# A change to a kernel

A Trainium2 kernel in raw Bass. Each change is traced through the code before it is run; then its result is given, and at the end why.

## The inputs

From the reference program:

~~~python
D_MODEL = 1024
BATCH = 1
SEQ = 256
DEPTH = 2
N_MIXERS = 2
N_RET = (DEPTH + 1) // 2
N_LRU = DEPTH // 2
RET_HEADS = D_MODEL // 256
RET_DK = 256
RET_DV = 2 * RET_DK
RET_QK_W = RET_HEADS * RET_DK
RET_V_W = RET_HEADS * RET_DV
RET_CHUNK = 128
ROPE_BASE = 10000.0
LRU_WIDTH = 1536
LRU_BLOCK = 256
LRU_BLOCKS = LRU_WIDTH // LRU_BLOCK
LRU_CONV = 4
LRU_C = 8.0
D_FF = ((8 * D_MODEL // 3 + 255) // 256) * 256
NORM_EPS = 1e-6
DEPTH_2 = 1
GRID_W = 64
CTX_LEN = 256
D_SSD = D_MODEL
SSD_HEADDIM = 64
SSD_HEADS = D_SSD // SSD_HEADDIM
SSD_GROUPS = 4
SSD_HEADS_PER_GROUP = SSD_HEADS // SSD_GROUPS
SSD_STATE = 128
CONV_W = 5
CHUNK = 128
CONV_DIM = D_SSD + 2 * SSD_GROUPS * SSD_STATE
D_FOURIER = D_MODEL // 2
FOURIER_GROUPS = 4
FOURIER_CH = D_FOURIER // FOURIER_GROUPS
D_MIX = D_SSD + D_FOURIER
D_PROJ = D_SSD + CONV_DIM + 2 * SSD_HEADS + D_FOURIER
N_EXPERT_GROUPS = 4
EXPERTS_PER_GROUP = 8
N_EXPERTS = N_EXPERT_GROUPS * EXPERTS_PER_GROUP
TOP_K_INNER = 2
def setup_inputs(seed=0):
    out = dict(first_inputs(seed))
    for name, value in second_inputs(seed + 1).items():
        if name != "x":
            out[name + "_2"] = value
    return out
def setup_inputs(seed=0):
    import zlib
    import numpy as np
    out = dict(_drawn_inputs(seed))
    spreads = {}
    factors = {'lru_gate_b': 14.461,
     'ctx_2': 4.232,
     'norm1_2': 2.885,
     'conv_b_2': 8.0,
     'd_skip_2': 200.0,
     'ssd_norm_2': 3.546,
     'b_rg_2': 21.957,
     'b_re_2': 18.345,
     'norm2_2': 3.251}
    for name, (base, spread) in spreads.items():
        noise = np.random.default_rng([zlib.crc32(name.encode()), seed]).standard_normal(out[name].shape)
        drawn = base * np.exp(spread * noise) if base else spread * noise
        out[name] = jnp.asarray(drawn.astype(out[name].dtype))
    for name, factor in factors.items():
        out[name] = (out[name] * factor).astype(out[name].dtype)
    return out
~~~

## The kernel

This version passes the check below. Parts that the changes do not touch are left out, as marked.

~~~python
from contextlib import ExitStack
import numpy as np
import concourse.bass as bass
from concourse import mybir
F32 = mybir.dt.float32
F32R = mybir.dt.float32r
I32 = mybir.dt.int32
ALU = mybir.AluOpType
ACT = mybir.ActivationFunctionType
AX_X = mybir.AxisListType.X
P = 128
T = 256
# ... lines 13 to 18 left out
KL = LW // P
# ... lines 20 to 23 left out
SH, SP_, SG_, SN = 16, 64, 4, 128
KX, KB = D // P, SG_ * SN // P
CONV = 5
CPAD = CONV // 2
ND = 2 * SH
FG = 4
NG, NJ, FE = 4, 8, 512
NE = NG * NJ
# ... lines 32 to 81 left out
TILE, _seq = {}, []
# ... lines 83 to 124 left out
_tiles("state", SG_)
def head_order():
    yield "cb", 0
    yield "row", 0
    yield "row", 1
    for pair in range(SH // 2):
        if pair + 1 < SH // 2:
            if pair % 2:
                yield "cb", (pair + 1) // 2
            yield "row", 2 * pair + 2
            yield "row", 2 * pair + 3
# ... lines 136 to 142 left out
    TILE[_item] = _n
def two_blocks(nc, a, out):
    ctx = ExitStack()
    with ctx:
# ... lines 147 to 154 left out
        ps = ctx.enter_context(nc.psum_tensor("ps", [P, 8, 512], F32))
# ... lines 156 to 169 left out
        act2 = sb("act2", [P, 2, 512])
# ... lines 171 to 181 left out
        def cut(v, *dims):
            if len(dims) == 1:
                return v
            if len(dims) == 2:
                return v.rearrange("p (a b) -> p a b", b=dims[1])
            return v.rearrange("p (a b c) -> p a b c", b=dims[1], c=dims[2])
        def at(off, *dims, of=None):
            return cut((work if of is None else of)[:, off:off + int(np.prod(dims))], *dims)
# ... lines 190 to 219 left out
        hcat = cut(flat_hm, KD, 2 * T)
        pad3 = at(0, 3, 2, T + 2 * CPAD)
        conv2 = at(1024, 2, 2, T, of=flat_sq)
        wctx = act2[:, :, 0:T]
        ctxT = at(1560, KD, T)
        xs_lat, b_lat, c_lat = at(1560, KX, T), at(3608, KB, T), at(4632, KB, T)
        xs_tok, b_tok = at(5656, 4, D), at(9752, 2, KB * P)
        mix = at(10776, KX + FG, T)
        h0 = at(0, SG_, 512, of=flat_sq)
        dtx, dta, dtb, dtc = (flat_sq[0:ND, 512 * i:512 * i + 512] for i in range(4))
        scr = flat_cst[0:ND, 2048:2560]
        wfour = act2[:, :, T:2 * T]
        spec = at(2048, 2, T, of=flat_cst)
        elog, sneg, stot = small[0:ND, 161:162], small[0:ND, 160:161], small[0:ND, 162:163]
        tok6 = at(256, 6, ND, of=small)
        xw = cut(flat_hm, 4, D)
        decm = at(0, 4, 768, of=flat_hm)
        ce_at = [at(3072 + 512 * i, 512, of=flat_hm) for i in range(2)] + [at(512 * i, 512, of=flat_cst) for i in range(2)]
        xf, xb = xs_tok[:, 0:2, :], xs_tok[:, 2:4, :]
        cbx = at(0, 2, 2, 384)
        ysq = [at(9752, 512), at(10264, 512), at(2048, 512, of=flat_cst), at(0, 512, of=flat_sq)]
        ccs = cst[:, 0:256]
        clx, slx = at(256, 2, T, of=flat_cst), at(768, 2, T, of=flat_cst)
        smask = at(1280, 2, 384, of=flat_cst)
        zz = at(0, 2, 512)
        t_tok = cut(flat_hm[:, KD * T:2 * KD * T], 2, D)
        macc = SQ
        wroute = at(0, KD, NG + NE)
        logits = at(288, 2, NG + NE)
        posP, gateP = at(7360, NE // 2 + 1, 4), at(7428, NE // 2 + 1, 4)
        msk, gw, pos1 = at(512, 2, NE), at(576, 2, NE), at(640, 2, NE)
        rt = at(704, 24, 64)
        S2, SGb, SGt = at(2240, 2, T), at(2752, 2, T), at(3264, 2, T)
        xg = at(3776, KD, P)
        gs, hs, hT = at(4800, FE), at(5312, FE), at(6848, KE, P)
        yp = at(5824, D)
        slot_full = [sem(f"slot_full{i}") for i in range(RING)]
        x_in = [sem(f"x_in{j}") for j in range(4)]
        first_in = [sem(f"first_in{j}") for j in range(4)]
        slot_used = [sem(f"slot_used{i}") for i in range(RING)]
        bank_full = [sem(f"bank_full{i}") for i in range(ROT)]
        bank_read = [sem(f"bank_read{i}") for i in range(ROT)]
        s = {n: sem(n) for n in (
            "ld_vec", "rtok_full", "rtok_ready", "g_ready", "gate_hi", "gate_lo",  "ld_glob", "ld_ret", "ld_ssd", "ld_ctx", "ld_wdt", "ld_wfour", "ld_route",
            "ones_set", "csil_zero", "csil_ready", "w_hi_ready", "w_lo_ready", "chunk_used", "in_hi_ready", "in_lo_ready",
# ... lines 265 to 271 stand in the diff
        def bank(t):
            return ps[:, t % ROT, :]
        def await_room(pe, t):
            if t >= ROT:
                pe.wait_ge(bank_read[t % ROT], t // ROT)
        def await_full(eng, t):
            eng.wait_ge(bank_full[t % ROT], t // ROT + 1)
        def await_read(eng, t):
            eng.wait_ge(bank_read[t % ROT], t // ROT + 1)
        def chunks_by(name, j):
            first, count = CHUNK_AT[name]
            if name == "ret_v":
                return first + 4 * (j + 1) + 2
            if name == "ret_out" or name.startswith("ffn_out"):
                return min(first + -(-2 * (j + 1) * (KV if name == "ret_out" else KF) // BPC) + 2, CHUNKS)
            if name in OUTER and j < 4:
                return first + 10 + j // 2
            upto = first + 2 * (j + 1) + 2
            return min(upto, first + count) if name == "lru_y" else upto
        def await_unit(eng, u):
            if u:
                eng.wait_ge(slot_full[SLOT[u]], 16 * (TURN[u] + (SLOT[u] != 0)))
            else:
                for j in range(4):
                    eng.wait_ge(first_in[j], 16)
        def rstd_of(n):
            return act2[:, 0, 0:T] if n == 9 else rstd[:, :]
        NORMS = [("ret", 0), ("x", 0), ("ffn", 0), ("x", 1), ("lru", 0), ("x", 2), ("ffn", 1), ("x", 3), ("h", 0), ("h", 1),
                 ("h", 2), ("h", 3), ("h", 4)]
        def await_norm(eng, n):
            kind, i = NORMS[n]
            if kind == "ffn":
                await_read(eng, TILE[f"ffn_in{i}", KF - 1])
            elif kind == "ret":
                eng.wait_ge(s["rope_done"], 2 * HEADS)
            elif kind == "lru":
                eng.wait_ge(s["pool_ready"], KL)
            else:
                eng.wait_ge(s["h_ready"] if kind == "h" else s["x_ready"], KD * (i + 1))
        block = ctx.enter_context(nc.Block())
# ... lines 312 to 347 left out
                        early = 1 if n >= RING - 2 else 0
                        sp.wait_ge(slot_used[EXPERT_SLOT[n]], r * (EXPERT_UNITS // RING) + (DENSE_USES[EXPERT_SLOT[n]] + early))
                        load_expert(n, n)
                    expert_rest(r * (EXPERT_UNITS // RING))
            sp.wait_ge(s["h_ready"], KD * 5)
            sp.dma_start(out, H).then_inc(s["out_done"], 16)
            sp.wait_ge(s["out_done"], 16)
        @block.gpsimd
        def _(pool):
            for j in range(4):
                pool.wait_ge(first_in[j], 16)
            pool.dma_start(cst[:, :], a["ret_cst"]).then_inc(s["ld_ret"], 16)
            pool.dma_start(iota[:, :], a["glob"][:, 0:CAP]).then_inc(s["ld_glob"], 16)
            pool.dma_start(ident[:, :], a["glob"][:, CAP:CAP + P]).then_inc(s["ld_glob"], 16)
            pool.dma_start(upper[:, :], a["glob"][:, CAP + P:CAP + 2 * P]).then_inc(s["ld_glob"], 16)
            pool.dma_start(wdt[:, :, :], a["wdt"]).then_inc(s["ld_wdt"], 16)
            steps = [0]
            def settle(x):
                x.then_inc(s["pool_step"], 1)
                steps[0] += 1
                pool.wait_ge(s["pool_step"], steps[0])
            def sum_squares(i):
                for j in range(1, 4):
                    pool.wait_ge(s["sq_ready"], 4 * i + j + 1)
                    settle(pool.tensor_tensor(out=sq2[:, 0:2, :], in0=sq2[:, 0:2, :], in1=sq2[:, 2 * j:2 * j + 2, :],
                                              op=ALU.add))
                pool.tensor_tensor(out=sq2[:, 0, :], in0=sq2[:, 0, :], in1=sq2[:, 1, :], op=ALU.add).then_inc(
                    s["sum_ready"], 1)
            rstd2 = rstd[:, :].unsqueeze(1).to_broadcast([P, 2, T])
            sum_squares(0)
            sum_squares(1)
            sum_squares(2)
            pool.wait_ge(s["rstd_ready"], 5)
            for j in range(KL):
                await_read(pool, TILE["lru_u", j] if j < KL // 2 else TILE["lru_y", j - KL // 2])
                v = upad[:, 2 * j:2 * j + 2, LPAD:] if j < KL // 2 else gy[:, 2 * j - KL:2 * j - KL + 2, :]
                pool.tensor_tensor(out=v, in0=v, in1=rstd2, op=ALU.mult).then_inc(s["pool_ready"], 1)
            sum_squares(3)
            await_read(pool, TILE["ffn_out1", 3])
            pool.dma_start(cst[:, 0:2048], a["ssd_cst"]).then_inc(s["ld_ssd"], 16)
# ... lines 388 to 393 stand in the diff
        def _(pe):
            left = []
            def weights(name, i):
                u = UNIT_AT[name, i]
                await_unit(pe, u)
                if u:
                    left.append(slot_used[SLOT[u - 1]])
                return ring[SLOT[u]]
            def mm(o, l, r, start, stop, inc=None):
                i = pe.matmul(o, l, r, start=start, stop=stop)
                if left:
                    assert inc is None
                    i.then_inc(left.pop(), 1)
                elif inc is not None:
                    i.then_inc(inc, 1)
            def gemm(name, tile, mtiles, ktiles, src, ready=None, cols=T, per=2, first_block=0, first_tile=0):
                for m in range(mtiles):
                    t = TILE[tile, first_tile + m // per]
                    if m % per == 0:
                        await_room(pe, t)
                    for c in range(ktiles):
                        b = first_block + m * ktiles + c
                        if b % BPU == 0:
                            gemm.w = weights(name, b // BPU)
                        if m == 0 and ready is not None:
                            ready(c)
                        last = c == ktiles - 1 and (m % per == per - 1 or m == mtiles - 1)
                        mm(bank(t)[:, (m % per) * cols:(m % per + 1) * cols], gemm.w[:, (b % BPU) * P:(b % BPU + 1) * P],
                           src(c), c == 0, c == ktiles - 1, bank_full[t % ROT] if last else None)
            def input_split(i):
                return lambda c: pe.wait_ge(s["in_lo_ready"], KD * i + c + 1)
            behind = [False]
            def chunk_begin(n):
                pe.wait_ge(s["w_lo_ready"], n + 1)
                chunk_end()
                behind[0] = True
            def chunk_end():
                if behind[0]:
                    left.append(s["chunk_used"])
                behind[0] = False
# ... lines 434 to 482 left out
            def mod_cols(i):
                await_read(pe, TILE["mod", i])
                for m in range(4):
                    n = 2 * (4 * i + m)
                    mm(ps[:, MODB, n:n + 2], act2[:, i % 2, m * P:(m + 1) * P], col("fold", 0, 2), True, True,
# ... lines 488 to 550 left out
            def values(h):
                await_read(pe, TILE[f"s{h}", 0])
                await_read(pe, TILE["v", 2 * h + 1])
# ... lines 554 to 559 left out
            def turn_head(h):
                for tau in range(2):
                    t = TILE[f"t{h}", tau]
                    await_room(pe, t)
                    await_read(pe, TILE[f"o{h}", tau])
# ... lines 565 to 646 left out
            def dft_in(g):
                t = TILE["dft", 3 * g]
                await_room(pe, t)
                if g == 0:
                    await_read(pe, TILE["ssd_f", 1])
# ... lines 652 to 654 left out
            def dft_tokens(g):
                t = TILE["dft", 3 * g + 1]
                await_room(pe, t)
                await_read(pe, TILE["dft", 3 * g])
# ... lines 659 to 662 left out
            def dft_out(g):
                t = TILE["dft", 3 * g + 2]
                await_room(pe, t)
                await_read(pe, TILE["dft", 3 * g + 1])
# ... lines 667 to 679 left out
            pe.wait_ge(s["dt_ready"], 1)
# ... lines 681 to 694 left out
            gate_tile(3)
            dft_out(2)
            dft_out(3)
            pe.wait_ge(s["xw_ready"], 4)
            await_read(pe, TILE["turn", KX + KB - 1])
            await_read(pe, TILE["turn", KX + KB - 2])
            for g in range(SG_):
                t = TILE["state", g]
                await_room(pe, t)
                for d in range(2):
                    for tau in range(2):
                        mm(bank(t)[:, d * 256:(d + 1) * 256], b_tok[:, tau, g * P:(g + 1) * P],
                           xw[:, 2 * d + tau, g * 256:(g + 1) * 256], tau == 0, tau == 1,
                           bank_full[t % ROT] if d == 1 and tau == 1 else None)
            def y_sums(j):
                pe.wait_ge(s["sq_ready"], 4 * 6 + j + 1)
                for c in range(2):
                    mm(ps[:, STAT, 0:T], ones[:, :], ysq[j][:, c * T:(c + 1) * T], j == 0 and c == 0, j == 3 and c == 1,
                       s["stats_full"] if j == 3 and c == 1 else None)
            pe.wait_ge(s["wt_ready"], KX + 2 * KB)
            for kind, i in head_order():
                if kind == "cb":
                    t = TILE["cb", i]
                    await_room(pe, t)
                    for j in range(2):
                        mm(bank(t)[:, j * T:(j + 1) * T], b_lat[:, i, j * P:(j + 1) * P], c_lat[:, i, :], True, True,
                           bank_full[t % ROT] if j == 1 else None)
                elif kind == "row":
                    t = TILE["row", i]
                    await_room(pe, t)
                    for d in range(2):
                        n = d * SH + i
                        mm(bank(t)[:, d * T:(d + 1) * T], ident[0:ND, n:n + 1].to_broadcast([ND, P]), a_lat[:, :], True,
                           True, bank_full[t % ROT] if d == 1 else None)
                else:
                    t = TILE["y", i]
                    await_room(pe, t)
                    if i == 0:
                        pe.wait_ge(s["xd_ready"], 4)
# ... lines 734 to 739 stand in the diff
                            head = slice(h * SP_, (h + 1) * SP_)
                            dm, state_of = decm[:, h % 4, :], h0[:, h // 4, :]
                            x, cols, y = (
                                (xf[:, 0, head], slice(0, T), dm[:, 0:T]),
                                (xb[:, 0, head], slice(0, P), dm[:, T:T + P]),
                                (xf[:, 1, head], slice(P, T), dm[:, 384:384 + P]),
                                (xb[:, 1, head], slice(0, T), dm[:, 384 + P:768]),
                                (state_of[:, lo:lo + SP_], slice(0, T), ce_at[h % 4][:, 0:T]),
                                (state_of[:, 256 + lo:256 + lo + SP_], slice(0, T), ce_at[h % 4][:, T:2 * T]))[part]
                            mm(bank(t)[rows, cols], x, y, part == 0, part == 5,
                               bank_full[t % ROT] if part == 5 and h % 2 else None)
                    if i % 2 and i > 1:
                        y_sums(i // 2 - 1)
            for j in range(4):
                await_room(pe, TILE["mix_out", j])
            for b in range(KD * (KX + FG)):
                c, m = (KX + b // KD, b % KD) if b < KD * FG else ((b - KD * FG) % KX, (b - KD * FG) // KX)
                t = TILE["mix_out", m // 2]
                if b % BPU == 0:
                    w = weights("mix_out", b // BPU)
                if b == KD * FG:
                    y_sums(3)
                if m == 0:
                    if c < KX:
                        pe.wait_ge(s["h_ready"], KD * 2 + c + 1)
                    else:
                        await_read(pe, TILE["dft", 3 * (c - KX) + 2])
                last = c == KX - 1 and m % 2 == 1
                mm(bank(t)[:, m % 2 * T:(m % 2 + 1) * T], w[:, b % BPU * P:(b % BPU + 1) * P], mix[:, c, :],
                   c == KX and m % 2 == 0, last, bank_full[t % ROT] if last else None)
            left.append(slot_used[SLOT[DENSE - 1]])
            norm_sums(squares_of_input(7))
            pe.wait_ge(s["ld_route"], 16)
            pe.wait_ge(s["h_ready"], KD * 4)
            t = TILE["route", 0]
            for tau in range(2):
                for half in range(2):
                    tt = TILE["t_tok", 2 * tau + half]
                    await_room(pe, tt)
# ... lines 779 to 792 left out
            for j in range(4):
                await_read(pe, TILE["t_tok", j])
# ... lines 795 to 858 left out
        def _(act):
            steps = [0]
            def fn(o, i, f, inc=None, **kw):
                x = act.activation(o, i, f, **kw)
                if inc is not None:
                    x.then_inc(inc, 1)
                return x
# ... lines 866 to 869 left out
            def read(t, o, f=ACT.Copy, cols=512, **kw):
                await_full(act, t)
# ... lines 872 to 878 left out
            def inv_rms(n):
# ... lines 880 to 882 left out
                settle(fn(lnb[:, :], ps[:, STAT, 0:T], ACT.Ln, scale=1.0 / D, bias=col("eps")))
                fn(rstd_of(n), lnb[:, :], ACT.Exp, s["rstd_ready"], scale=-0.5)
            def modulated(k, dst, gain, shift):
                for c in range(KD):
                    act.wait_ge(s["scaled_ready"], KD * k + c + 1)
                    fn(dst(c), dst(c), ACT.Identity, s["h_ready"], scale=gain(c), bias=shift(c))
            def next_input(i, name, units):
# ... lines 890 to 892 left out
                for j in range(4):
                    for c in (2 * j, 2 * j + 1):
# ... lines 895 to 898 left out
                        fn(in_hi[:, c, :], X[:, c, :], ACT.Identity, s["in_hi_ready"], scale=col("norm_g", 2 * i * KD + c))
# ... lines 900 to 908 left out
            def mod_read(i):
                if i >= 2:
                    act.wait_ge(s["mod_full"], i - 1)
                read(TILE["mod", i], act2[:, i % 2, :])
            def mixer_out(name, before=None):
                for j in range(4):
# ... lines 915 to 917 left out
                    await_full(act, t)
# ... lines 919 to 942 left out
            fn(csil[:, :, 0:2], cut(col("c", 0, 2 * KD), KD, 2), ACT.Silu, s["csil_ready"])
            for j in range(8):
                weights_hi(chunks_by("ret_g", j))
                await_read(act, TILE["g", j])
                fn(pairs(sg, j), pairs(sg, j), ACT.Silu, s["g_ready"])
            for j in range(8):
                h, tau = divmod(j, 2)
                weights_hi(chunks_by("ret_v", h))
                if j == 0:
                    act.wait_ge(s["rtok_ready"], 1)
                    act.wait_ge(s["lsp_dve"], 1)
                    fn(lsp[:, 0, :], lsp[:, 0, :], ACT.Exp, s["lsp_act"], scale=-1.0)
# ... lines 955 to 957 left out
                read(TILE["v", j], v[:, tau, h * DV:(h + 1) * DV], ACT.Identity, scale=rtok[:, tau:tau + 1])
# ... lines 959 to 962 left out
            def gate_hi(h):
                for tau in range(2):
                    await_read(act, TILE[f"t{h}", tau])
                    part = slice(tau * P, (tau + 1) * P)
                    fn(sg_hi[:, 4 * h:4 * h + 4, part], sg[:, 4 * h:4 * h + 4, part], ACT.Copy, s["gate_hi"])
            def deviation(h):
                for j in (2 * h, 2 * h + 1):
                    act.wait_ge(s["omv_ready"], j + 1)
                    fn(osd[:, j:j + 1], omv[:, j, 1:2], ACT.Sqrt, s["osd_ready"], bias=col("eps"))
# ... lines 972 to 976 left out
            def ffn(layer):
                for j in range(KF // 2):
                    weights_hi(chunks_by(f"ffn_in{layer}", 2 * j))
                    await_read(act, TILE[f"ffn_in{layer}", 2 * j])
                    fn(act2[:, j % 2, :], act2[:, j % 2, :], ACT.Silu, s["silu_ready"])
# ... lines 982 to 985 left out
            for j in range(KL // 2):
                t = TILE["lru_u", j]
                weights_hi(chunks_by("lru_u", j))
                await_full(act, t)
                fn(upad[:, 2 * j:2 * j + 2, LPAD:], cut(bank(t), 2, T), ACT.Copy, bank_read[t % ROT])
# ... lines 991 to 999 left out
            for n in range(KL // 2):
                for gate in range(2):
                    t = TILE["lru_gate", 2 * n + gate]
                    await_full(act, t)
                    for m in range(2):
                        i = 2 * n + m
                        o = (r_tiles(i) if gate == 0 else li[:, i:i + 1, :]).rearrange("p a b -> p (a b)")
                        fn(o, bank(t)[:, m * T:(m + 1) * T], ACT.Sigmoid, bank_read[t % ROT] if m == 1 else None,
                           bias=col("lgate_b", gate * KL + i))
            act.wait_ge(s["lsp_dve"], 3)
            await_read(act, TILE["lru_gate", KL - 1])
            await_read(act, TILE["lru_gate", KL - 2])
            for n in range(3):
                for i in range(4 * n, 4 * n + 4):
                    fn(la[:, i, :], r_tiles(i)[:, 0, :], ACT.Exp, s["a_ready"] if i % 4 == 3 else None,
                       scale=nsp8[:, i:i + 1])
# ... lines 1016 to 1019 left out
                for i in range(4 * n, 4 * n + 4):
                    fn(r_tiles(i)[:, 0, :], r_tiles(i)[:, 0, :], ACT.Tanh, s["th_ready"] if i % 4 == 3 else None,
                       scale=sp8[:, i:i + 1])
# ... lines 1023 to 1042 left out
            def padded(m):
                t = TILE["ssd_in", m]
                await_full(act, t)
                if m >= 3:
                    act.wait_ge(s["conv_ready"], m - 2)
                if m < KX + KB:
                    fn(pad3[:, m % 3, :, CPAD:CPAD + T], cut(bank(t), 2, T), ACT.Copy, bank_read[t % ROT])
                else:
                    fn(pad3[:, m % 3, 1, CPAD:CPAD + T], bank(t)[:, 0:T], ACT.Copy, bank_read[t % ROT])
            def silu_tile(m):
                act.wait_ge(s["conv_ready"], m + 1)
                o = xs_lat[:, m, :] if m < KX else b_lat[:, m - KX, :] if m < KX + KB else c_lat[:, m - KX - KB, :]
# ... lines 1055 to 1057 left out
            def turned_tile(m):
                t = TILE["turn", m]
                await_full(act, t)
                if m < KX:
                    fn(xs_tok[:, :, m * P:(m + 1) * P], cut(bank(t), 4, P), ACT.Copy, bank_read[t % ROT])
                else:
                    g = m - KX
                    fn(b_tok[:, :, g * P:(g + 1) * P], cut(bank(t)[:, 0:T], 2, P), ACT.Copy, bank_read[t % ROT])
# ... lines 1066 to 1077 left out
            act.wait_ge(s["dt_dve"], 1)
            fn(dtb, dtb, ACT.Exp, s["dt_act"], scale=-1.0)
            fn(elog, col("a_log", rows=ND), ACT.Exp, s["dt_act"])
            act.wait_ge(s["dt_dve"], 2)
            fn(dta, dtc, ACT.Ln, s["dt_act"])
            for j in range(2):
                read(TILE["ssd_f", j], pairs(mix, 4 + j))
            act.wait_ge(s["dt_dve"], 3)
            fn(dtc[:, 0:T], dtc[:, 0:T], ACT.Exp, s["dt_act"])
            def gate_tile(j):
                read(TILE["ssd_z", j], pairs(mix, j), ACT.Silu)
            def y_square(j):
                act.wait_ge(s["y_ready"], 2 * j + 2)
                fn(ysq[j], pairs(xs_lat, j), ACT.Square, s["sq_ready"])
            def dft_in(g):
                read(TILE["dft", 3 * g], zz[:, g % 2, :])
            def dft_tokens(g):
                read(TILE["dft", 3 * g + 1], spec[:, g % 2, :], cols=T)
            def dft_out(g):
                read(TILE["dft", 3 * g + 2], mix[:, KX + g, :], cols=T)
            act.wait_ge(s["conv_ready"], KX + 2 * KB)
            gate_tile(0)
            dft_in(0)
            dft_in(1)
            gate_tile(1)
            act.wait_ge(s["dt_ready"], 1)
            dft_tokens(0)
            dft_tokens(1)
            dft_in(2)
            dft_in(3)
            gate_tile(2)
            dft_out(0)
            dft_out(1)
            dft_tokens(2)
            dft_tokens(3)
            gate_tile(3)
            dft_out(2)
            dft_out(3)
            for g in range(SG_):
                read(TILE["state", g], h0[:, g, :])
            await_read(act, TILE["dt_tok", 0])
            for h in range(SH):
                t = TILE["row", h]
                await_full(act, t)
# ... lines 1122 to 1137 stand in the diff
            inv_rms(10)
            squares(X, lambda j: await_read(act, TILE["mix_out", j]))
            inv_rms(11)
            modulated(2, lambda c: H[:, c, :], lambda c: coef[:, 2, c:c + 1], lambda c: mod[:, 3 * KD + c, 0:1])
            for tau in range(2):
                for half in range(2):
                    read(TILE["t_tok", 2 * tau + half], t_tok[:, tau, half * 512:(half + 1) * 512])
            act.wait_ge(s["exp_arg"], 1)
            fn(rt[:, 1, 0:8], rt[:, 0, 0:8], ACT.Exp, s["exp_ready"])
            act.wait_ge(s["exp_arg"], 2)
            fn(rt[:, 14, 0:2], rt[:, 13, 0:2], ACT.Exp, s["exp_ready"])
            act.wait_ge(s["route_ready"], 1)
            n_rounds = act.value_load(rounds[0:1, 0:1], min_val=1, max_val=T // CAP)
            def gathered(count):
                act.wait_ge(s["gath_full"], count)
                for half in range(2):
                    fn(xg[:, 4 * half:4 * half + 4, :].rearrange("p a b -> p (a b)"), ps[:, 2 + half, :], ACT.Copy,
                       s["xg_ready"])
            gathered(1)
            with act.Fori(0, n_rounds) as r:
                with act.Fori(0, EXPERT_UNITS // BODY) as b:
                    for par in range(2):
                        pair = r * (NE // 2) + b * 2 + par
                        act.wait_ge(s["gu_full"], pair * 2 + 1)
                        fn(gs, ps[:, 0, :], ACT.Silu, s["gs_ready"])
                        act.wait_ge(s["ht_full"], pair + 1)
                        fn(hT[:, :, :].rearrange("p a b -> p (a b)"), ps[:, 0, :], ACT.Copy, s["ht_ready"])
                        gathered(pair + 2)
                        act.wait_ge(s["y_full"], pair + 1)
                        fn(yp, ps[:, 4:6, :].rearrange("p a b -> p (a b)"), ACT.Copy, s["yp_ready"])
            squares(X, x_after(4))
            inv_rms(12)
        @block.vector
        def _(dve):
            steps = [0]
            def settle(x):
                x.then_inc(s["dve_step"], 1)
                steps[0] += 1
                dve.wait_ge(s["dve_step"], steps[0])
            def tt(o, x, y, op, inc=None):
                i = dve.tensor_tensor(out=o, in0=x, in1=y, op=op)
                if inc is not None:
                    i.then_inc(inc, 1)
                return i
            def ts(o, x, s1, op0, s2=None, op1=None, inc=None):
                i = dve.tensor_scalar(o, x, s1, s2, op0, op1) if op1 is not None else dve.tensor_scalar(o, x, s1, None, op0)
                if inc is not None:
                    i.then_inc(inc, 1)
                return i
            def stt(o, x, sc, y, op0, op1, inc=None):
                i = dve.scalar_tensor_tensor(out=o, in0=x, scalar=sc, in1=y, op0=op0, op1=op1)
                if inc is not None:
                    i.then_inc(inc, 1)
                return i
            MUL, ADD, SUB, MAX, EQ = ALU.mult, ALU.add, ALU.subtract, ALU.max, ALU.is_equal
            def log1p_end(e, w, l, x, o):
                settle(ts(w, w, 1.0, SUB))
# ... lines 1195 to 1202 left out
            def weights_lo(upto):
                for n in range(chunk[0], upto):
                    u, lo = CHUNK_UNIT[n]
                    dve.wait_ge(s["w_hi_ready"], n + 1)
                    tt(part_lo(n)[:, :], ring[SLOT[u]][:, lo:lo + CHUNK], part_hi(n)[:, :].bitcast(F32), SUB,
# ... lines 1208 to 1216 left out
            rstd2 = rstd[:, :].unsqueeze(1).to_broadcast([P, 2, T])
# ... lines 1218 to 1223 left out
            def remainder(i, c):
                dve.wait_ge(s["in_hi_ready"], KD * i + c + 1)
                stt(in_lo[:, c, :], X[:, c, :], gain_of(2 * i)(c), in_hi[:, c, :].bitcast(F32), MUL, SUB, s["in_lo_ready"])
# ... lines 1227 to 1252 left out
            for j in range(8):
# ... lines 1254 to 1256 left out
                await_full(dve, t)
                tt(sg[:, 2 * j:2 * j + 2, :], cut(bank(t), 2, T), rstd2, MUL, bank_read[t % ROT])
            dve.wait_ge(s["rtok_full"], 1)
            ts(rtok, ps[:, STAT, T:T + 2], 1.0 / P, MUL, inc=s["rtok_ready"])
            weights_lo(chunks_by("ret_v", 0))
            dve.wait_ge(s["lsp_act"], 1)
            ts(lsp[:, 1, :], lsp[:, 0, :], 1.0, ADD, inc=s["lsp_dve"])
            weights_lo(chunks_by("ret_v", 1))
            dve.wait_ge(s["lsp_act"], 2)
            settle(ts(nsp8, ap, -1.0, MUL))
            log1p_end(lsp[:, 0, :], lsp[:, 1, :], lsp[:, 2, :], nsp8, sp8)
            settle(ts(sp8, sp8, 8.0, MUL))
            ts(nsp8, sp8, -1.0, MUL, inc=s["lsp_dve"])
            weights_lo(chunks_by("ret_v", 2))
            dve.wait_ge(s["ld_ret"], 16)
            tt(cut(rcos, 2, T), cut(rcos, 2, T), rstd2, MUL)
            settle(tt(cut(rsin, 2, T), cut(rsin, 2, T), rstd2, MUL))
            weights_lo(chunks_by("ret_v", 3))
            for kind, dst in (("q", q), ("k", k)):
                for h in range(HEADS):
                    t = TILE[kind, h]
                    weights_lo(chunks_by(f"ret_{kind}", h))
                    await_full(dve, t)
# ... lines 1280 to 1283 left out
                    await_read(dve, t)
                    tt(dst[:, 2 * h, :], rope_tmp[:, 0, 0:T], rope_tmp[:, 1, T:2 * T], SUB)
                    tt(dst[:, 2 * h + 1, :], rope_tmp[:, 0, T:2 * T], rope_tmp[:, 1, 0:T], ADD, s["rope_done"])
            def decayed(h):
                t = TILE[f"s{h}", 0]
                await_full(dve, t)
                tt(sT[:, h % 2, :], bank(t)[:, 0:384], decay[:, h, :], MUL, bank_read[t % ROT])
            def head_norm(h):
                for tau in range(2):
                    j, t = 2 * h + tau, TILE[f"o{h}", tau]
                    await_full(dve, t)
                    settle(dve.bn_stats(ost[:, j, :], bank(t)))
                    dve.bn_aggr(omv[:, j, :], ost[:, j, :]).then_inc(s["omv_ready"], 1)
                for tau in range(2):
# ... lines 1298 to 1300 left out
                    ts(on[:, j % 4, :], bank(t), omv[:, j, 0:1], SUB, ors[:, j:j + 1], MUL, bank_read[t % ROT])
            def gated(h):
                for tau in range(2):
                    t = TILE[f"t{h}", tau]
                    await_full(dve, t)
# ... lines 1306 to 1308 left out
                    tt(g4, g4, cut(bank(t), 4, P), MUL, bank_read[t % ROT])
            def gate_lo(h):
                for tau in range(2):
# ... lines 1312 to 1314 left out
                    tt(lo, sg[:, 4 * h:4 * h + 4, tau * P:(tau + 1) * P], hi.bitcast(F32), SUB, s["gate_lo"])
# ... lines 1316 to 1321 left out
            def ffn(layer):
                for j in range(KF // 2):
                    tg, tu = TILE[f"ffn_in{layer}", 2 * j], TILE[f"ffn_in{layer}", 2 * j + 1]
                    hid, hi = cut(act2[:, j % 2, :], 2, T), hid_hi[:, 2 * j:2 * j + 2, :]
# ... lines 1326 to 1329 left out
                    await_full(dve, tg)
                    tt(hid, cut(bank(tg), 2, T), rstd2, MUL, bank_read[tg % ROT])
                    weights_lo(chunks_by(f"ffn_in{layer}", 2 * j + 1))
                    await_full(dve, tu)
                    tt(scaled_up, cut(bank(tu), 2, T), rstd2, MUL, bank_read[tu % ROT])
                    await_read(dve, tu)
# ... lines 1336 to 1338 left out
                    tt(hid_lo[:, 2 * j:2 * j + 2, :], hid, hi.bitcast(F32), SUB, s["hid_ready"])
# ... lines 1340 to 1344 left out
            for i in range(KL):
# ... lines 1346 to 1348 left out
                settle(ts(uc[:, i, :], upad[:, i, 0:T], wk[0], MUL, col("lconv_b", i), ADD))
# ... lines 1350 to 1356 left out
            await_read(dve, TILE["lru_gate", KL - 1])
# ... lines 1358 to 1382 left out
            bm = col("b_mod", 0, 6 * KD).unsqueeze(2).to_broadcast([P, 6 * KD, 2])
# ... lines 1384 to 1392 left out
            def conv(m):
                lo = 0 if m < KX + KB else 1
                await_read(dve, TILE["ssd_in", m])
# ... lines 1396 to 1399 left out
                settle(ts(o, src[0], col("conv_w", m), MUL, col("conv_b", m), ADD))
# ... lines 1401 to 1408 left out
            await_full(dve, t)
            ts(dtx, bank(t)[0:ND, :], col("dt_bias", rows=ND), ADD, inc=bank_read[t % ROT])
            for m in range(KX + KB, KX + 2 * KB):
                conv(m)
            await_read(dve, t)
            dve.wait_ge(s["wt_ready"], KX + 2 * KB)
            stt(dtb, dtx, -1.0, dtx, MUL, MAX, s["dt_dve"])
            dve.wait_ge(s["dt_act"], 2)
            ts(dtc, dtb, 1.0, ADD, inc=s["dt_dve"])
            dve.wait_ge(s["dt_act"], 3)
            log1p_end(dtb, dtc, dta, dtx, scr)
            settle(ts(sneg, elog, -1.0, MUL))
            dve.memset(dtb, 1.0)
            settle(ts(dta, scr, sneg, MUL))
            for half in range(2):
# ... lines 1424 to 1427 left out
                if half == 0:
                    ts(stot, fw[:, T - 1:T], 1.0, MUL)
                settle(dve.tensor_tensor_scan(dtx[:, 0:T][:, ::-1], dtb[:, 0:T], dta[:, lo:hi][:, ::-1], 0.0, MUL, ADD))
                settle(ts(dst, fw, col("forward", rows=ND), MUL))
                settle(stt(dst, dtx[:, 0:T], col("backward", rows=ND), dst, MUL, ADD))
            ts(dtc[:, 0:T], dtc[:, 0:T], stot, SUB, -1.0, MUL, inc=s["dt_dve"])
            dve.wait_ge(s["dt_act"], 4)
            tt(dtx[:, 0:T], dtc[:, 0:T], scr[:, 0:T], MUL)
            ts(dtx[:, T:2 * T], scr[:, T:2 * T], 1.0, MUL, inc=s["dt_ready"])
            t = TILE["dt_tok", 0]
            await_full(dve, t)
            dve.tensor_copy(tok6[:, :, :].rearrange("p a b -> p (a b)"), bank(t)[:, 0:6 * ND]).then_inc(bank_read[t % ROT], 1)
            await_read(dve, t)
            for m in range(KX):
                await_read(dve, TILE["turn", m])
            await_full(dve, TILE["ssd_z", 3])
            for d in range(2):
                for tau in range(2):
                    w16 = tok6[:, 4 + tau, d * SH:(d + 1) * SH].unsqueeze(2).to_broadcast([P, SH, SP_])
                    tt(cut(xw[:, 2 * d + tau, :], SH, SP_), cut(xs_tok[:, tau, :], SH, SP_), w16, MUL, s["xw_ready"])
            dve.wait_ge(s["xw_ready"], 4)
            for d, x in ((0, xf), (1, xb)):
                for tau in range(2):
                    w16 = tok6[:, 2 + tau, d * SH:(d + 1) * SH].unsqueeze(2).to_broadcast([P, SH, SP_])
                    tt(cut(x[:, tau, :], SH, SP_), cut(xb[:, tau, :], SH, SP_), w16, MUL, s["xd_ready"])
            def y_out(pair):
                t = TILE["y", pair]
                await_full(dve, t)
                yx = xs_lat[:, pair, :]
                stt(yx, yx, col("d_skip", pair), bank(t)[:, 0:T], MUL, ADD, bank_read[t % ROT])
                await_read(dve, t)
                if pair == 0:
                    for j in range(4):
                        await_read(dve, TILE["ssd_z", j])
                tt(yx, yx, mix[:, pair, :], MUL, s["y_ready"])
            def masked(g):
                t = TILE["cb", g]
                await_full(dve, t)
                if g >= 2:
                    dve.wait_ge(s["m_ready"], 4 * (g - 1))
                bk, o = bank(t), cbx[:, g % 2]
                tt(o[:, 0, 0:T], bk[:, 0:T], smask[:, 0, 0:T], MUL)
# ... lines 1470 to 1489 stand in the diff
                dm = decm[:, h % 4, :]
                tt(dm, dm, cbx[:, h // 4 % 2].rearrange("p a b -> p (a b)"), MUL, s["m_ready"])
                if h % 2 == 0 and h >= 4:
                    y_out(h // 2 - 2)
            y_out(KX - 2)
            y_out(KX - 1)
            normed(10, lambda c: xs_lat[:, c, :], lambda c: mix[:, c, :], lambda c: col("ssd_norm", c))
            for j in range(4):
                t = TILE["mix_out", j]
                await_full(dve, t)
                for m in range(2):
                    c = 2 * j + m
                    stt(X[:, c, :], bank(t)[:, m * T:(m + 1) * T], mod[:, 2 * KD + c, 0:1], X[:, c, :], MUL, ADD,
                        bank_read[t % ROT] if m == 1 else None)
            normed(11, lambda c: X[:, c, :], lambda c: H[:, c, :])
            dve.memset(macc[:, :, :], 0.0)
            dve.memset(yp, 0.0).then_inc(s["yp_ready"], 1)
            dve.memset(SGt[:, 0, :], 0.0).then_inc(s["sc_free"], 1)
            dve.memset(SGt[:, 1, :], 0.0).then_inc(s["sc_free"], 1)
            t = TILE["route", 0]
            await_full(dve, t)
            bias = col("b_route", 0, NG + NE).unsqueeze(1).to_broadcast([P, 2, NG + NE])
            tt(logits[:, :, :], cut(bank(t)[:, 0:128], 2, 64)[:, :, 0:NG + NE], bias, ADD, bank_read[t % ROT])
            await_read(dve, t)
            def wide(x, n):
                return x.unsqueeze(2).to_broadcast([P, 2, n])
            def reduce(o, x, op):
                return dve.tensor_reduce(o, x, AX_X, op)
            def first_max(o, x, top, tmp, n):
                settle(reduce(top, x, MAX))
                settle(tt(o, x, wide(top, n), EQ))
                settle(tt(o, o, col("desc", NJ - n, n).unsqueeze(1).to_broadcast([P, 2, n]), MUL))
                settle(reduce(tmp, o, MAX))
                settle(tt(o, o, wide(tmp, n), EQ))
            def r2(i):
                return rt[:, i, 0:2]
            def r2n(i, n):
                return cut(rt[:, i, 0:2 * n], 2, n)
            lg = logits[:, :, 0:NG]
            top, tmp, og = r2(2), r2(3), r2n(4, NG)
            first_max(og, lg, top, tmp, NG)
            tt(r2n(0, NG), lg, wide(top, NG), SUB, s["exp_arg"])
            pick = rt[:, 16, 0:64].rearrange("p (t j g) -> p t j g", t=2, g=NG)
            le = logits[:, :, NG:NG + NE].rearrange("p t (g j) -> p t j g", g=NG)
            for tau in range(2):
                i = tt(pick[:, tau], le[:, tau], og[:, tau:tau + 1, :].to_broadcast([P, NJ, NG]), MUL)
# ... lines 1536 to 1543 left out
            tt(r2(13), r2(10), r2(9), SUB, s["exp_arg"])
            settle(tt(r2n(11, NJ), o1, o2, ADD))
            for tau in range(2):
                i = tt(cut(msk[:, tau, :], NG, NJ), og[:, tau, :].unsqueeze(2).to_broadcast([P, NG, NJ]),
                       r2n(11, NJ)[:, tau:tau + 1, :].to_broadcast([P, NG, NJ]), MUL,
# ... lines 1549 to 1551 left out
            settle(ts(r2(15), r2(14), 1.0, ADD))
# ... lines 1553 to 1558 left out
            for tau in range(2):
                i = tt(cut(gw[:, tau, :], NG, NJ), og[:, tau, :].unsqueeze(2).to_broadcast([P, NG, NJ]),
                       r2n(21, NJ)[:, tau:tau + 1, :].to_broadcast([P, NG, NJ]), MUL)
            settle(i)
            t = TILE["route", 1]
            await_full(dve, t)
            dve.wait_ge(s["msk_ready"], 1)
            settle(stt(pos1[:, :, :], cut(bank(t)[:, 0:2 * NE], 2, NE), 1.0, msk[:, :, :], ADD, MUL))
            pP = posP[:, 0:NE // 2, :].rearrange("p a (t e) -> p t a e", t=2)
            gP = gateP[:, 0:NE // 2, :].rearrange("p a (t e) -> p t a e", t=2)
            for tau in range(2):
                ts(pP[:, tau], cut(pos1[:, tau, :], NE // 2, 2), 1.0, SUB)
                i = ts(gP[:, tau], cut(gw[:, tau, :], NE // 2, 2), 1.0, MUL)
            settle(i)
            ts(posP[:, NE // 2, :], posP[:, 0, :], float(CAP), SUB)
            settle(dve.tensor_copy(gateP[:, NE // 2, :], gateP[:, 0, :]))
            settle(reduce(rt[:, 22, 0:1], bank(t)[:, 2 * NE:3 * NE], MAX))
            settle(ts(rt[:, 22, 1:2], rt[:, 22, 0:1], float(CAP), ALU.is_gt, 1.0, ADD))
# ... lines 1577 to 1580 left out
            ts(rt[:, 23, 0:1], rt[:, 22, 0:1], 1.0, MUL, inc=s["moe_init"])
            n_rounds = dve.value_load(rounds[0:1, 0:1], min_val=1, max_val=T // CAP)
            iota4 = iota[:, :].unsqueeze(1).to_broadcast([P, 4, CAP])
            def scatter_add(use0, n0):
                for part in range(4):
                    dve.wait_ge(s["sc_full"], use0 + (n0 + part + 1))
                    m2 = macc[:, 2 * part:2 * part + 2, :]
                    tt(m2, m2, cut(ps[:, 6 + (n0 + part) % 2, :], 2, T), ADD, s["sc_free"])
            def select(lo, par, count):
                pc = posP.rearrange("p a b -> p (a b)")[:, bass.ds(lo, 4)].unsqueeze(2).to_broadcast([P, 4, CAP])
                gc = gateP.rearrange("p a b -> p (a b)")[:, bass.ds(lo, 4)].unsqueeze(2).to_broadcast([P, 4, CAP])
                tt(cut(S2[:, par, :], 4, CAP), iota4, pc, EQ, s["eq_ready"])
                dve.wait_ge(s["eq_ready"], count)
                tt(cut(SGb[:, par, :], 4, CAP), cut(S2[:, par, :], 4, CAP), gc, MUL, s["sel_ready"])
            select(0, 0, 1)
            with dve.Fori(0, n_rounds) as r:
# ... lines 1597 to 1608 left out
                ts(posP.rearrange("p a b -> p (a b)"), posP.rearrange("p a b -> p (a b)"), float(CAP), SUB,
                   inc=s["moe_init"])
# ... lines 1611 to 1672 left out
def _layout(i):
# ... lines 1674 to 1686 left out
    c0 = b0 + SG_ * SN
    t0 = c0 + SG_ * SN
# ... lines 1689 to 1730 left out
    put("forward", np.ones((SH, 1), np.float32), SH)
    put("backward", (np.arange(ND) >= SH).astype(np.float32)[:, None], ND)
# ... lines 1733 to 1750 left out
~~~

## The check

Each version is built for the chip and then run in the instruction-level simulator with its race detector on. The run must end, and the outputs must be finite and agree with the reference within bounds. A version can fail by a data race, a semaphore race, a deadlock, NaN or inf, wrong values, a read of memory that it has not written, or a refusal by the build. The simulator fills memory that was never written with NaN and refuses most reads of bytes that still belong to an earlier tile. The race detector takes semaphore waits and drains, with what follows from them, as order. Queue order serves between TensorE's matmuls and transposes, except in the row-tile case below; on another engine it does not order a compute instruction's write after an earlier compute instruction's read, whatever the distance. It also counts as data races, when nothing orders them, two engines on one PSUM bank and 32-partition quadrant, reads included; two matmuls from different row tiles of one tiling mode into one bank and quadrant; and two Pool instructions in which different Q7 cores both read or both write the same 16 partitions, the cores being counted from each operand's start partition. A wait on an engine's compute instruction covers its earlier compute instructions. Most reads of SBUF or PSUM bytes last written under another tensor's name are refused, padding included.

## Change 1, to the kernel above

~~~diff
--- before.py
+++ after.py
@@ -265,7 +265,7 @@
             "sq_ready", "osq_ready", "sum_ready", "silu_ready", "hid_ready", "gy_ready", "pool_ready", "pool_step", "stats_full", "rstd_ready", "scaled_ready", "h_ready", "x_ready", "rope_done",
             "on_ready", "omv_ready", "osd_ready", "pads_zero", "uc_ready", "lsp_dve", "lsp_act", "a_ready",
             "th_ready", "lsq_arg", "lsq_ready", "go_ready", "mod_full", "mod_ready", "conv_ready", "wt_ready",
-            "dt_dve", "dt_act", "dt_ready", "xw_ready", "xd_ready", "rl_ready", "ce_ready", "dec_ready",
+            "dt_dve", "dt_act", "dt_ready", "xw_ready", "xd_ready", "rl_ready", "cl_ready", "ce_ready", "dec_ready",
             "m_ready", "y_ready", "exp_arg", "exp_ready", "msk_ready", "route_ready", "moe_init",
             "eq_ready", "sel_ready", "gath_full", "xg_ready", "sc_full", "sc_free", "gu_full", "gs_ready",
             "hs_ready", "ht_full", "ht_ready", "y_full", "yp_ready", "out_done", "dve_step", "act_step")}
@@ -388,6 +388,14 @@
             pool.dma_start(ctxT, a["ctx"]).then_inc(s["ld_ctx"], 16)
             pool.wait_ge(s["mod_full"], 12)
             pool.dma_start(wfour, a["wfour"].rearrange("p (a b) n -> p a (b n)", a=2)).then_inc(s["ld_wfour"], 16)
+            await_full(pool, TILE["state", SG_ - 1])
+            for h in range(SH):
+                await_read(pool, TILE["row", h])
+                if h >= 4:
+                    await_full(pool, TILE["y", h // 2 - 2])
+                cg = c_lat[:, h // 4:h // 4 + 1, :].to_broadcast([P, 2, T])
+                pool.tensor_tensor(out=cut(ce_at[h % 4], 2, T), in0=cut(act2[:, h % 2, :], 2, T), in1=cg, op=ALU.mult).then_inc(
+                    s["ce_ready"], 1)
             pool.wait_ge(s["y_ready"], KX)
             pool.dma_start(wroute, a["wroute"]).then_inc(s["ld_route"], 16)
         @block.tensor
@@ -734,6 +742,7 @@
                         await_read(pe, TILE["state", 2])
                         await_read(pe, TILE["state", 3])
                     pe.wait_ge(s["m_ready"], 2 * i + 2)
+                    pe.wait_ge(s["ce_ready"], 2 * i + 2)
                     for part in range(6):
                         for h in (2 * i, 2 * i + 1):
                             rows, lo = slice(h % 2 * SP_, (h % 2 + 1) * SP_), h % 4 * SP_
@@ -1122,16 +1131,15 @@
                 if h >= 4:
                     await_full(act, TILE["y", h // 2 - 2])
                 dm = decm[:, h % 4, :]
-                for j in range(2):
-                    mid = T - j * P
-                    fn(dm[:, j * 384:j * 384 + mid], bank(t)[:, j * P:T], ACT.Relu, scale=-1.0, bias=tok6[:, j, h:h + 1])
-                    fn(dm[:, j * 384 + mid:(j + 1) * 384], bank(t)[:, T:T + (j + 1) * P], ACT.Relu, s["rl_ready"] if j else None,
-                       scale=-1.0, bias=tok6[:, j, SH + h:SH + h + 1])
+                fn(dm[:, 0:T], bank(t)[:, 0:T], ACT.Relu, scale=-1.0, bias=tok6[:, 0, h:h + 1])
+                fn(dm[:, T:384], bank(t)[:, T:T + P], ACT.Relu, s["rl_ready"], scale=-1.0, bias=tok6[:, 0, SH + h:SH + h + 1])
                 if h >= 2:
                     act.wait_ge(s["ce_ready"], h - 1)
+                act.wait_ge(s["cl_ready"], h + 1)
                 fn(act2[:, h % 2, :], bank(t), ACT.Exp, bank_read[t % ROT])
                 act.wait_ge(s["rl_ready"], h + 1)
-                fn(dm, dm, ACT.Exp, s["dec_ready"], scale=-1.0)
+                fn(dm[:, 0:384], dm[:, 0:384], ACT.Exp, scale=-1.0)
+                fn(dm[:, 384:768], dm[:, 384:768], ACT.Exp, s["dec_ready"])
                 if h >= 7 and h % 4 == 3:
                     y_square(h // 4 - 1)
             y_square(3)
@@ -1470,20 +1478,22 @@
                 tt(o[:, 0, T:384], bk[:, 0:P], smask[:, 0, T:384], MUL)
                 tt(o[:, 1, 0:P], bk[:, T + P:2 * T], smask[:, 1, 0:P], MUL)
                 tt(o[:, 1, P:384], bk[:, T:2 * T], smask[:, 1, P:384], MUL, bank_read[t % ROT])
-            def from_state(h):
-                await_read(dve, TILE["row", h])
+            def clamped(h):
+                t = TILE["row", h]
+                await_full(dve, t)
                 if h >= 4:
                     await_full(dve, TILE["y", h // 2 - 2])
-                cg = c_lat[:, h // 4:h // 4 + 1, :].to_broadcast([P, 2, T])
-                tt(cut(ce_at[h % 4], 2, T), cut(act2[:, h % 2, :], 2, T), cg, MUL, s["ce_ready"])
+                dm = decm[:, h % 4, :]
+                ts(dm[:, 384:384 + P], bank(t)[:, P:T], tok6[:, 1, h:h + 1], SUB, 0.0, ALU.min)
+                ts(dm[:, 384 + P:768], bank(t)[:, T:2 * T], tok6[:, 1, SH + h:SH + h + 1], SUB, 0.0, ALU.min, inc=s["cl_ready"])
             await_full(dve, TILE["state", SG_ - 1])
             masked(0)
-            from_state(0)
+            clamped(0)
             for h in range(SH):
                 if h + 1 < SH:
                     if (h + 1) % 4 == 0:
                         masked((h + 1) // 4)
-                    from_state(h + 1)
+                    clamped(h + 1)
                 if h % 4 == 0:
                     await_read(dve, TILE["cb", h // 4])
                 dve.wait_ge(s["dec_ready"], h + 1)
~~~

### Trace

1. Hunks in diff order.
 - Semaphore list: adds `cl_ready`.
 - Pool: after the `wfour` load, a 16-trip loop multiplies `act2[:, h % 2, :]` by `c_lat` into `ce_at[h % 4]` and increments `ce_ready`.
 - TensorE: before each y pair, adds `pe.wait_ge(s["ce_ready"], 2 * i + 2)`.
 - ScalarE: four Relu from the row bank become two, writing `dm[:, 0:384]`; `cl_ready` is waited before the Exp into `act2`; the in-place Exp is split into `dm[:, 0:384]` (scale -1) and `dm[:, 384:768]` (scale 1).
 - VectorE: `from_state` goes; `clamped(h)` reads the row bank by two `tensor_scalar` into `dm[:, 384:768]` and increments `cl_ready`.

2. `cl_ready` counts. `clamped` increments once per head, on its second `ts`: 1 after head 0, 8 after head 7, 16 after head 15. ScalarE waits `h + 1`: 1, 8, 16. One incrementing engine, one waiting engine, monotone. No mismatch. The total number of semaphores cannot be formed because the values of `RING` and `ROT` are left out; one name is a small growth.

3. Pool operands. `act2`, `c_lat`, `flat_hm` and `flat_cst` are SBUF, so the rule in the Trainium skill's PSUM page that GpSimd cannot touch PSUM is respected. All operands start at partition 0 with 128 partitions, so each core keeps its own 16 partitions from one trip to the next.

4. Is Pool's data ready? `await_read(pool, TILE["row", h])` waits for the increment carried by `fn(act2[:, h % 2, :], bank(t), ACT.Exp, bank_read[t % ROT])`. That is the producer of `act2`, and it comes after ScalarE's earlier `silu_tile` writes of `c_lat`, which the wait covers. Destination reuse: `ce_at[0]` and `ce_at[1]` lie in `flat_hm`, earlier `xw`; `await_full(pool, TILE["state", SG_ - 1])` covers the state matmuls that read `xw`, and earlier TensorE reads of the constants under `ce_at[2]` and `ce_at[3]`. From h = 4, `await_full` on y pair `h // 2 - 2` covers the last reader of `ce_at[h % 4]`: heads 4 and 5 wait pair 0, which used heads 0 and 1; head 15 waits pair 5, heads 10 and 11. This closes.

5. Consumers of `ce_ready`. Pool gives 1 to 16. TensorE for pair 0 waits 2, pair 3 waits 8, pair 7 waits 16. The old code got this ordering through VectorE's `m_ready`, because `from_state` came earlier on that queue; the added wait replaces it. ScalarE's `act.wait_ge(s["ce_ready"], h - 1)` protects `act2` parity: head 2 waits 1 (head 0 consumed), head 15 waits 14 (head 13 consumed). This closes.

6. The arithmetic of the second half. Old: Exp(-Relu(tok - row)) = exp(min(row - tok, 0)). New: `SUB` then `ALU.min` with 0.0, then Exp at scale 1: the same value. Columns: old j = 1 had `mid = 128`, filling `dm[:, 384:512]` from `bank(t)[:, P:T]` and `dm[:, 512:768]` from `bank(t)[:, T:2 * T]`. The new lines use exactly these, with `tok6[:, 1, h]` and `tok6[:, 1, SH + h]`. The first half keeps j = 0: 256 columns plus 128. The values agree.

7. Ordering on `dm`. `rl_ready` still rises once per head, on the second Relu, and ScalarE waits `h + 1` before the first in-place Exp, which reads only those Relu outputs. The second Exp reads VectorE's bytes after `cl_ready >= h + 1`. `dec_ready` sits on the last Exp and a wait on it covers the first. VectorE's overwrite of `dm` from h = 4 waits the y pair that read it. `tok6` was written by VectorE's own `tensor_copy`, followed by `await_read(dve, t)`. Operand legality: each `ts` has one PSUM input, a [P, 1] pointer scalar and an immediate, an SBUF output. No fault here.

8. Possible deadlock. For head 0, VectorE needs only row 0 full after `masked(0)`; ScalarE then gets `cl_ready` 1 and releases the row; Pool gives `ce_ready` 1. In trip h = 0 VectorE issues `clamped(1)` before it waits `dec_ready` 1, and nothing in `clamped(1)` waits for ScalarE's finish of head 1. In trip 3, `masked(1)` and `clamped(4)` wait cb 1, row 4 and y 0; y 0 needs `m_ready` 2 and `ce_ready` 2, from trips 0 and 1 and from Pool's first two trips. At the last, trip 14 gives `cl_ready` 16 and trip 15 adds none. No cycle shows. Where `head_order` yields the y items is among the lines left out.

9. The row bank now has two readers. Is there order between them? ScalarE, head h:
 `await_full(act, t)`, the y wait from h = 4, `fn(dm[:, 0:T], bank(t)[:, 0:T], ACT.Relu, ...)`, `fn(dm[:, T:384], bank(t)[:, T:T + P], ACT.Relu, ...)`, and only then `act.wait_ge(s["cl_ready"], h + 1)`.
 VectorE, head h:
 `await_full(dve, t)`, the same y wait, `ts(dm[:, 384:384 + P], bank(t)[:, P:T], ...)`, `ts(dm[:, 384 + P:768], bank(t)[:, T:2 * T], ...)`.
 Both read bank `t % ROT` on all 128 partitions, hence all four quadrants, and both are released by the same `bank_full` increment.

10. Could another wait order them? Take h = 0: VectorE before `clamped(0)` waits state 3 and cb 0, both TensorE events; ScalarE before its Relus has read the state tiles and waited `dt_tok`. VectorE has waited for no ScalarE event as late as the Relu of row 0, nor ScalarE for VectorE's `clamped(0)`. Take h = 1: VectorE issues `clamped(1)` in trip 0 before `dve.wait_ge(s["dec_ready"], 1)`, while ScalarE's Relus for row 1 follow head 0's Exps and its latest `cl_ready` wait is for 1. Take h = 8: VectorE's latest `dec_ready` wait is 7 (head 6), and ScalarE's latest `cl_ready` wait is 8 (head 7); neither reaches the other's row 8 reads. h = 15 has the same form: `dec_ready` 14 and `cl_ready` 15. `rl_ready` is waited only by ScalarE. Only the Exp into `act2` is ordered after VectorE's reads.

11. Does a pair of reads matter? The Trainium skill's PSUM page states that ScalarE and VectorE on one bank and quadrant at once raise a collision, reads against reads included, even at disjoint columns. The check counts the pair as a data race, and semaphore order is absent for every head. The removed code had only ScalarE reading the row bank; `from_state` read SBUF `act2` after `await_read`.

12. Weighing. Pool's move, the counts, the arithmetic and buffer reuse hold on the printed lines. The fault is the unordered row-bank reads by ScalarE's Relus and VectorE's `clamped`, met already at row 0 and repeated for all 16 heads. The `cl_ready` wait stands too late to cover the Relus. The forecast is a data race reported as a PSUM bank conflict.

Verdict before the run: it fails with a data race (chance of passing: 4 in 100).

### Result

The version failed with a data race.

~~~text
PsumBankConflict: PSUM bank conflict (core 0): Activation READ(ps) and the earlier DVE READ(ps) both use PSUM bank 1, partitions 0-31, and nothing orders them: the earlier instruction is DVE instruction #739 and engine Activation is only synchronized with DVE instructions through #729.
Prior Instruction I-10803 : DVE TensorScalarPtr out=[dt.float32@HM_set+512:[[4096, 128], [1, 256]]] in=[dt.float32@ps_set+768:[[4096, 128], [1, 256]], dt.float32@small_set+304:[[640, 128], [1, 1]], 0] op0=AluOpType.subtract reverse0=False op1=AluOpType.min reverse1=False apply_transpose=False is_tensor_scalar_addr=False is_scalar_tensor_tensor=False is_tensor_tensor_scan=False negate_second_output=False  update:S[cl_ready]++1
Current Instruction I-9048 : ACT Activation wait:S[bank_full1]>=33 out=[dt.float32@HM_set:[[4096, 128], [1, 256]]] in=[dt.float32@ps_set+512:[[4096, 128], [1, 256]], dt.float32@small_set+256:[[640, 128], [1, 1]], -1, 0] func=ActivationFunctionType.Relu 
~~~

## Trying a fix

Step 9 found this fault. The message is head 0's case in bank 1: DVE #739 is the second `ts`, at ps+768; the Activation is the first Relu, at ps+512, synchronized only through #729. Moving the existing `cl_ready` wait before the Relus supplies the order.

~~~diff
--- before.py
+++ after.py
@@ -1132,9 +1132,9 @@
                     await_full(act, TILE["y", h // 2 - 2])
                 dm = decm[:, h % 4, :]
+                act.wait_ge(s["cl_ready"], h + 1)
                 fn(dm[:, 0:T], bank(t)[:, 0:T], ACT.Relu, scale=-1.0, bias=tok6[:, 0, h:h + 1])
                 fn(dm[:, T:384], bank(t)[:, T:T + P], ACT.Relu, s["rl_ready"], scale=-1.0, bias=tok6[:, 0, SH + h:SH + h + 1])
                 if h >= 2:
                     act.wait_ge(s["ce_ready"], h - 1)
-                act.wait_ge(s["cl_ready"], h + 1)
                 fn(act2[:, h % 2, :], bank(t), ACT.Exp, bank_read[t % ROT])
                 act.wait_ge(s["rl_ready"], h + 1)
~~~

`cl_ready` at `h + 1` covers both VectorE reads of row h, so all three ScalarE reads follow them, and `bank_read` still releases the bank after both engines. `clamped(h)` needs at most `dec_ready` of head `h - 2`, so the earlier wait closes no cycle. Counts and space stay as they were. What remains is a second fault behind the first, perhaps in Pool's new loop or in left-out lines; the printed waits speak against it. Chance of passing: 90 in 100.

The patched version passed the check.

The pass confirms that one `cl_ready` wait, moved ahead of the Relus, cures the fault: it orders all of ScalarE's reads of a row's bank after VectorE's. Every other line of the change stays. What it gives up is the overlap of ScalarE's Relus with VectorE's `clamped` on the same row; `clamped(h + 1)` can still run beside head h. The patched version was not run on a chip.

## Why change 1 failed

The rule that decides is the PSUM page's, repeated by the stated check: two engines on one bank and 32-partition quadrant need an order between them, reads included, and disjoint columns do not help. Before the change `from_state` read `act2` after `await_read`, so ScalarE alone read the row bank.

A run on a chip would be spoiled if the reads overlap in time: the PSUM page measured error 1004 and wrong read data for such a pair.

The trace in hindsight. The forecast was right. Steps 9 and 10 decided it, and step 11 supplied the read-read rule. One sentence fails as worded: step 10's "Only the Exp into `act2` is ordered after VectorE's reads"; both in-place Exps also follow the `cl_ready` wait, so it holds only among ScalarE's reads of that row's bank. Step 4's earlier reads under `ce_at[2]` and `ce_at[3]`, and step 8's place of the y items, rested on left-out lines. The first result settles that the build accepted the added semaphore, which step 2 left open. The patched version's pass supports the Pool loop, the counts and the arithmetic, which it keeps. It also speaks against a deadlock in the failing version, since the patch only moves one wait earlier.

To carry over. When a change lets a second engine touch a PSUM bank, check that waits or drains, directly or through another engine, order every pair of the two engines' accesses to one bank and quadrant, reads against reads included. A `bank_full` wait that both share does not order the two engines against each other, and disjoint columns do not separate them.
